# A change to a kernel

A Trainium2 kernel in raw Bass. Each change is traced through the code before it is run; then its result is given, and at the end why.

## The inputs

From the reference program:

~~~python
D_MODEL = 2048
BATCH = 1
SEQ = 256
DEPTH = 1
DEC_BATCH = 8
DEC_SEQ = 4
PAST_LEN = 2048
PAGE_SIZE = 128
ATT_HEADS = 8
KV_HEADS = 2
HEAD_DIM = 128
GROUP = ATT_HEADS // KV_HEADS
ROT_DIM = HEAD_DIM // 4
ROPE_THETA = 500000.0
IDX_HEADS = 16
IDX_DIM = 64
IDX_ROT_DIM = IDX_DIM // 4
IDX_SCALE = (IDX_HEADS ** -0.5) * (IDX_DIM ** -0.5)
TOPK_MAX = 256
Q_BLOCK = 128
SSM_WIDTH = 512
SSM_GROUP = 16
SSM_GROUPS = SSM_WIDTH // SSM_GROUP
SSM_STATE = 64
D_FF = 5504
CONV_W = 3
PLE_DIM = 256
EPS = 1e-6
ATT_Q_W = ATT_HEADS * HEAD_DIM
ATT_KV_W = KV_HEADS * HEAD_DIM
IDX_Q_W = IDX_HEADS * IDX_DIM
IN_SIZES = (ATT_Q_W, ATT_KV_W, ATT_KV_W, IDX_Q_W, IDX_DIM, IDX_HEADS, SSM_WIDTH, D_MODEL, D_MODEL)
IN_SPLITS = tuple(int(s) for s in np.cumsum(IN_SIZES)[:-1])
IN_WIDTH = int(sum(IN_SIZES))
kernel_name = "dsa_s5_gated_hybrid_step"
F32 = jnp.float32
~~~

The reference program's inputs, by name, type and shape:

~~~text
x_prompt: float32 [1, 256, 2048]
x_sample: float32 [8, 4, 2048]
cache_k: float32 [1, 160, 128, 2, 128]
cache_v: float32 [1, 160, 128, 2, 128]
cache_idx_k: float32 [1, 160, 128, 64]
state_ssm_re: float32 [1, 8, 32, 64]
state_ssm_im: float32 [1, 8, 32, 64]
state_conv: float32 [1, 8, 2, 11008]
page_table: int32 [8, 16]
p_prompt: float32 [1, 1, 256, 256]
p_sample: float32 [1, 8, 4, 256]
g_mix: float32 [1, 2048]
w_in: float32 [1, 2048, 7248]
g_q: float32 [1, 128]
g_k: float32 [1, 128]
ssm_a_re: float32 [1, 32, 64]
ssm_a_im: float32 [1, 32, 64]
ssm_log_dt: float32 [1, 32]
ssm_b_re: float32 [1, 32, 64, 16]
ssm_b_im: float32 [1, 32, 64, 16]
ssm_c_re: float32 [1, 32, 16, 64]
ssm_c_im: float32 [1, 32, 16, 64]
ssm_d: float32 [1, 512]
w_glu: float32 [1, 512, 512]
w_att_br: float32 [1, 1024, 2048]
w_ssm_br: float32 [1, 512, 2048]
w_o: float32 [1, 2048, 2048]
g_ffn: float32 [1, 2048]
w_up: float32 [1, 2048, 11008]
conv_w: float32 [1, 3, 11008]
conv_b: float32 [1, 11008]
w_down: float32 [1, 5504, 2048]
w_ple: float32 [1, 256, 2048]
g_ple: float32 [1, 2048]
g_pg: float32 [1, 2048]
w_pg: float32 [1, 2048, 2048]
~~~

## The kernel

This version passes the check below. Parts that the changes do not touch are left out, as marked.

~~~python
from contextlib import ExitStack
import numpy as np
import concourse.bass as bass
from concourse import mybir
# ... lines 5 to 10 stand in the diff
P = 128
D = 2048
TP = 256
NB, TQ = 8, 4
TS = NB * TQ
NT = TP + TS
# ... lines 17 to 19 left out
KD = D // P
HEADS, KVH, HD = 8, 2, 128
# ... lines 22 to 25 left out
G_SSM, C_SSM, N_SSM = 32, 16, 64
W_SSM = G_SSM * C_SSM
SPAIR = G_SSM // 2
FF = 5504
FT = FF // P
FG = 8
# ... lines 32 to 38 left out
C_Q, C_K, C_V, C_IQ, C_IK, C_U, C_GA = 0, 1024, 1280, 1536, 2560, 2640, 3152
EXT_S = 2 + TP
EXT = EXT_S + NB * (TQ + 2)
CONVN = EXT - 2
R_MIX, R_FFN, R_PG, R_PLE, R_DT, R_ARE, R_AIM, R_GQ, R_GK, R_D = 0, 16, 32, 48, 64, 80, 96, 112, 113, 114
R_ALL = R_D + W_SSM // P
# ... lines 45 to 51 stand in the diff
    f = np.float32
    pos = np.concatenate([np.arange(TP), np.tile(PAST + np.arange(TQ), NB)]).astype(f)
    def rope(width, rot, heads):
        half = rot // 2
# ... lines 56 to 60 left out
        turn = np.zeros((width, width))
# ... lines 62 to 77 left out
    off = np.zeros((TS, NB, TQ), f)
# ... lines 79 to 104 left out
class Steps:
    def __init__(self, eng, sem):
        self.eng, self.sem, self.n, self.off = eng, sem, 0, None
    def mark(self, ins):
        ins.then_inc(self.sem, 1)
        self.n += 1
        return self.n
    def wait(self):
        self.eng.wait_ge(self.sem, self.n if self.off is None else self.off + self.n)
    def link(self, ins):
        self.mark(ins)
        self.wait()
    def begin(self, i, per):
        self.base, self.per = self.n, per
        self.off = i * per
    def end(self, times):
        assert self.n - self.base == self.per, (self.n - self.base, self.per)
        self.off = None
        self.n = self.base + self.per * times
class Stream:
# ... lines 125 to 130 stand in the diff
        v = 16 * ((self.c + j) // self.SLOTS + 1)
        return v if self.off is None else self.off * (16 // self.SLOTS) + v
    def count(self, j=0):
        v = self.c + j + 1
        return v if self.off is None else self.off + v
    def begin(self, i, per):
        assert per % self.SLOTS == 0
        self.base, self.per, self.off = self.c, per, i * per
    def end(self, times):
        assert self.c - self.base == self.per
        self.off = None
        self.c = self.base + self.per * times
UNITS = {}
# ... lines 144 to 148 left out
    UNITS[_name] = _n
# ... lines 150 to 159 left out
class Pairs:
    def __init__(self):
        self.s, self.n, self.off = 0, [0, 0], None
    def before(self):
        v = self.n[self.s]
        return v if self.off is None else self.off + v
    def step(self):
        self.n[self.s] += 1
        self.s ^= 1
    def begin(self, i, per):
        self.base, self.per, self.off, self.s0 = list(self.n), per, i * per, self.s
    def end(self, times):
        assert self.s == self.s0 and all(x - y == self.per for x, y in zip(self.n, self.base))
        self.off, self.n = None, [x + self.per * times for x in self.base]
def build(nc, a, o):
    ctx = ExitStack()
    with ctx:
        def sb(name, shape, dt=F32):
# ... lines 178 to 194 stand in the diff
        rowsb = sb("rowsb", [TS, 2, P], BF16)
        headsel = sb("headsel", [80, P])
        wmask = sb("wmask", [P, 2 * NB, TS])
        small = sb("small", [R_ALL, P])
        cols = sb("cols", [P, R_ALL])
        convT = sb("convT", [P, 2 * FT, 20])
        tok = sb("tok", [P, 3, 512 + 80])
        sc = sb("sc", [P, 64])
        rstd = sb("rstd", [P, 2, NT])
# ... lines 204 to 221 stand in the diff
        out = [sem(f"products_out{s}") for s in range(2)]
# ... lines 223 to 225 left out
        consts_in, x_in, conv_in, small_in = sem("consts_in"), sem("x_in"), sem("conv_in"), sem("small_in")
        table_in, table_ready = sem("table_in"), sem("table_ready")
        idx_in = [sem(f"idx_keys_in{s}") for s in range(2)]
        x_ready = sem("x_transposed")
        squares, squares_used = sem("squares_ready"), sem("squares_used")
        var_ready, rstd_ready = sem("variance_ready"), sem("rstd_ready")
        normed = sem("normed")
        a_out = sem("projections_out")
        head_normed, roped, tok_ready = sem("head_normed"), sem("roped"), sem("tok_ready")
# ... lines 235 to 242 left out
        y_ready, z_ready, glu_ready = sem("y_ready"), sem("z_ready"), sem("glu_ready")
# ... lines 244 to 248 left out
        qz_ready, os_ready, o_ready = sem("qz_ready"), sem("os_ready"), sem("o_ready")
        k_used, v_used, s_free = sem("k_used"), sem("v_used"), sem("s_free")
        merged, x_step = sem("merged"), sem("residual_ready")
# ... lines 252 to 256 left out
        stored, state_stored = sem("stored"), sem("state_rows_stored")
# ... lines 258 to 270 left out
        def col(r):
            return cols[:, r:r + 1]
        def rows(tt):
            return P if tt < 2 else TS
# ... lines 275 to 281 stand in the diff
        relu = fo[:, 0:2048].rearrange("p (r n) -> p r n", r=4)
# ... lines 283 to 303 left out
        sg = fh[:, 1152:2304].rearrange("p (k t) -> p k t", k=4)
# ... lines 305 to 315 left out
        ext = fg[:, 0:1224].rearrange("p (e s n) -> p e s n", e=2, s=2)
# ... lines 317 to 323 stand in the diff
        sig = fg[:, 4608:5760].rearrange("p (e k t) -> p e k t", e=2, k=2)
# ... lines 325 to 327 left out
        w_in = a["w_in"][0]
        KC = KD // 2
        def load(sp, st, src, n):
# ... lines 331 to 333 left out
            sp.dma_start(ring[:, st.slot(), 0:k * n].rearrange("p (k n) -> p k n", n=n),
                         src.rearrange("(k p) n -> p k n", p=P)).then_inc(landed[st.slot()], 16)
            st.c += 1
        def load_pair(sp, st, w, c0, width=256):
            for kc in range(2):
                load(sp, st, w[kc * KC * P:(kc + 1) * KC * P, bass.ds(c0, width)], width)
        def products(pe, st, pr, rhs, widths, chunks=2, kt=KC):
# ... lines 341 to 356 stand in the diff
            st.c += chunks
# ... lines 358 to 366 left out
        def ffn(eng, st, pr, up, down, more=()):
            counted = ((st, 48),) + (((pr, 16),) if pr else ()) + tuple(more)
            for j in range(FG):
                up(j, 0, j)
            with eng.Fori(0, 2) as i:
                for x, per in counted:
                    x.begin(i, per)
                for gg in range(2):
                    for j in range(FG):
                        up(i * 16 + (FG * (1 + gg) + j), (1 + gg) % 2, j)
                    down(i * 16 + FG * gg, gg, FG)
            for x, _ in counted:
                x.end(2)
            for j in range(FT - 5 * FG):
                up(5 * FG + j, 1, j)
            down(4 * FG, 0, FG)
            down(5 * FG, 1, FT - 5 * FG)
# ... lines 384 to 390 stand in the diff
            for j in range(2):
# ... lines 392 to 399 left out
            for dst, t0, n in conv_at:
                w = slice(t0 * P, (t0 + n) * P)
                sp.dma_start(dst[0:16, 0:n * P], a["state_conv"][0].rearrange("b r n -> (b r) n")[:, w]).then_inc(conv_in, 16)
                sp.dma_start(dst[16:19, 0:n * P], a["conv_w"][0][:, w]).then_inc(conv_in, 16)
# ... lines 404 to 425 stand in the diff
                for d in range(2):
                    sp.dma_start(craw[:, :, r, d, :], a[f"ssm_c_{part}"][0].rearrange("(q r) c n -> (r c) q n", r=8)).then_inc(ssm_in, 16)
                sp.dma_start(ini_raw[:, r], a[f"state_ssm_{part}"][0].rearrange("b (j g) n -> (b j) (g n)", g=2)).then_inc(ssm_in, 16)
            sp.wait_ge(used, C_GLU)
# ... lines 430 to 471 left out
            sp.wait_ge(stored, 9 * 16)
# ... lines 473 to 475 left out
            for s in range(2):
# ... lines 477 to 482 stand in the diff
            rows16 = a["cache_idx_k"][0].rearrange("n (r j) d -> (n r) (j d)", j=SLOT)
# ... lines 484 to 493 stand in the diff
            pool.wait_ge(params, 1)
# ... lines 495 to 520 left out
            for half in range(2):
# ... lines 522 to 525 left out
                for b in range(4 * half, 4 * half + 4):
                    if b >= 2:
                        pool.wait_ge(pv_done, b - 1)
# ... lines 529 to 542 stand in the diff
# ... lines 543 to 546 left out
# ... lines 547 to 555 stand in the diff
            for j in range(12):
                if j < 10:
                    if j >= 4:
                        act.wait_ge(squares_used, 4 + j - 3)
                    nc.scalar.activation(oT[:, j % 4, :], qkvT[:, j, :], ACT.Square).then_inc(squares, 1)
# ... lines 561 to 568 left out
            for n in range(16 + 24):
# ... lines 570 to 576 left out
# ... lines 577 to 590 stand in the diff
            act.wait_ge(params_in, 2)
            nc.scalar.activation(ssmv[:, 12:14, :], ssmv[:, 10:12, :], ACT.Sin, scale=TURN).then_inc(act_params, 1)
# ... lines 593 to 597 left out
            for q in range(4):
                act.wait_ge(y_ready, q + 1)
                nc.scalar.activation(uT[:, q, :], yt[:, q, :], ACT.Gelu_apprx_tanh).then_inc(z_ready, 1)
# ... lines 601 to 606 stand in the diff
# ... lines 607 to 623 left out
            for half in range(2):
# ... lines 625 to 639 left out
                for b in range(4 * half, 4 * half + 4):
                    t0 = TP + b * TQ
                    for g in range(2):
# ... lines 643 to 645 left out
                        if k % 2 == 0:
                            act.wait_ge(k_filled, k + 1)
                            ins = nc.scalar.copy(oT[:, g * 4:g * 4 + 4, t0:t0 + TQ],
                                                 ps[:, 0, g * 48:g * 48 + 16].rearrange("p (r t) -> p r t", t=TQ))
                            if g:
# ... lines 651 to 663 stand in the diff
                src = ps[:, 2 * s:2 * s + 2, :]
                nc.scalar.copy(ext[:, e, :, 2:2 + TP], src[:, :, 0:TP])
                nc.scalar.copy(ext[:, e, :, EXT_S:EXT].rearrange("p s (b t) -> p s b t", b=NB)[:, :, :, 2:2 + TQ],
                               src[:, :, TP:NT].rearrange("p s (b t) -> p s b t", b=NB)).then_inc(out[s], 1)
                act.wait_ge(out[s], pr.before() + 1)
                act.sem_inc(ext_ready, 1)
                st.c += 2
# ... lines 671 to 706 stand in the diff
            v = Steps(ve, vec)
            V = nc.vector
# ... lines 709 to 724 stand in the diff
            for n, (_, t0, k) in enumerate(conv_at):
# ... lines 726 to 729 left out
            for n in range(12):
# ... lines 731 to 733 left out
                V.tensor_copy(xT[:, 4 * q:4 * q + 4, j * P:j * P + w],
# ... lines 735 to 743 stand in the diff
            V.tensor_copy(ikT[0:80, :], ps[0:80, 0, 0:NT]).then_inc(out[0], 1)
# ... lines 745 to 778 left out
            def rope(m, x, cos, sin, n=P):
                ve.wait_ge(filled, m + 1)
                V.tensor_tensor(rstd[0:n, 0, :], x, ropes[0:n, cos, :], ALU.mult)
                v.link(V.tensor_tensor(rstd[0:n, 1, :], ps[0:n, bank(m), 0:NT], ropes[0:n, sin, :], ALU.mult))
# ... lines 783 to 788 stand in the diff
                rope(UNITS["ropei"] + j, iqT[:, j, :], 2, 3)
# ... lines 790 to 987 left out
            for n in range(2):
                _, free = pr.s, out[pr.s]
# ... lines 990 to 997 stand in the diff
# ... lines 998 to 1034 left out
            for half in range(2):
# ... lines 1036 to 1055 left out
                for b in range(4 * half, 4 * half + 4):
# ... lines 1057 to 1063 left out
                    if k % 2:
                        ve.wait_ge(k_filled, k + 1)
                        for g in range(2):
                            ins = V.tensor_copy(oT[:, g * 4:g * 4 + 4, t0:t0 + TQ],
                                                ps[:, 1, g * 48:g * 48 + 16].rearrange("p (r t) -> p r t", t=TQ))
# ... lines 1069 to 1082 stand in the diff
                for n in range(2):
                    src, free = taken(ve, st, pr)
                    x = xT[:, bass.ds(i * 4 + 2 * n, 2), :]
                    V.tensor_tensor(x, x, src, ALU.add).then_inc(free, 1)
            st.end(4)
            pr.end(4)
# ... lines 1089 to 1095 stand in the diff
            cout_s = cout[:, :, :, 2:18].rearrange("p s f (b t) -> p s f b t", b=NB)
            gl_s = gl[:, :, EXT_S:EXT].rearrange("p e (b t) -> p e b t", b=NB)
            cv_s = cv[:, :, 1, EXT_S:EXT].rearrange("p e (b t) -> p e b t", b=NB)
            def up(t, g, j):
# ... lines 1100 to 1116 left out
                for s in range(2):
                    v.mark(V.tensor_copy(cout_s[:, s, one].rearrange("p o b t -> p (o b) t"), ext_s[:, e, s, :, TQ:TQ + 2]))
# ... lines 1119 to 1127 stand in the diff
            def down(t, g, k):
                for n in range(8):
                    src, free = taken(ve, st, pr, 1)
                    x = xT[:, 2 * n:2 * n + 2, :]
                    V.tensor_tensor(x, x, src, ALU.add).then_inc(free, 1)
# ... lines 1133 to 1150 left out
            for n in range(8):
                s = pr.s
                ve.wait_ge(ple_filled, n + 1)
                V.tensor_copy(pl[:, 2 * n:2 * n + 2, :], ps[:, 2 * s:2 * s + 2, 0:NT]).then_inc(out[s], 1)
                pr.step()
# ... lines 1156 to 1162 stand in the diff
            ve.wait_ge(freed[m % 4], m // 4 + 1)
# ... lines 1164 to 1187 left out
        def _(pe):
            st, pr = Stream(), Pairs()
            T = nc.tensor
            def square_sum(m, base):
# ... lines 1192 to 1198 left out
                        mm.then_inc(squares_used, 1)
# ... lines 1200 to 1206 stand in the diff
# ... lines 1207 to 1215 left out
            for n in range(12):
# ... lines 1217 to 1221 left out
                                     ident[0:w, 0:w])
# ... lines 1223 to 1237 stand in the diff
                m = UNITS["qkn"] + j
                fill_wait(pe, m)
                pe.wait_ge(squares, 4 + j + 1)
                T.matmul(ps[:, bank(m), 0:NT], ones, oT[:, j % 4, :], start=True, stop=True).then_inc(filled, 1)
# ... lines 1242 to 1306 left out
            with pe.Fori(0, 8) as i:
# ... lines 1308 to 1314 stand in the diff
            for n in range(2):
# ... lines 1316 to 1356 left out
            T.transpose(ps[0:32, bank(m), 0:P], ssmv[:, 20:22, :].rearrange("p r j -> p (r j)"), ident).then_inc(filled, 1)
# ... lines 1358 to 1360 left out
                mm = T.transpose(ps[:, bank(m + 1), r * P:(r + 1) * P], src, ident)
# ... lines 1362 to 1368 stand in the diff
# ... lines 1369 to 1400 left out
            for half in range(2):
# ... lines 1402 to 1444 left out
                for b in range(4 * half, 4 * half + 4):
# ... lines 1446 to 1450 left out
                    T.matmul(dst, spN[:, c], tok[0:TS, 2, 256:512], start=False, stop=True).then_inc(pv_done, 1)
                    s = turn()
                    pe.wait_ge(os_ready, b + 1)
                    for g in range(2):
# ... lines 1455 to 1479 stand in the diff
            pe.wait_ge(normed, 2)
            def up(t, g, j):
# ... lines 1482 to 1498 stand in the diff
                fill_wait(pe, m)
# ... lines 1500 to 1512 left out
            for n in range(8):
# ... lines 1514 to 1522 left out
                if n % 4 == 3:
# ... lines 1524 to 1529 stand in the diff
            with pe.Fori(0, 4) as i:
# ... lines 1531 to 1537 stand in the diff
            for n in range(12):
# ... lines 1539 to 1565 left out
    for name, shape, _ in OUTPUTS:
# ... lines 1567 to 1570 left out
~~~

## The check

Each version is built for the chip and then run in the instruction-level simulator with its race detector on. The run must end, and the outputs must be finite and agree with the reference within bounds. A version can fail by a data race, a semaphore race, a deadlock, NaN or inf, wrong values, a read of memory that it has not written, or a refusal by the build. The simulator fills memory that was never written with NaN and refuses most reads of bytes that still belong to an earlier tile.

## Change 1, to the kernel above

~~~diff
--- before.py
+++ after.py
@@ -5,6 +5,7 @@
 from concourse.alu_op_type import AluOpType as ALU
 ACT = mybir.ActivationFunctionType
 F32 = mybir.dt.float32
+F32R = mybir.dt.float32r
 BF16 = mybir.dt.bfloat16
 I32 = mybir.dt.int32
 AX = mybir.AxisListType.X
@@ -45,7 +46,7 @@
 TURN = 2 * np.pi
 TURN_HI = 6.28125
 TURN_LO = float(TURN - 6.28125)
-UP_STEPS = 2 + 2 + 4 + 3 + 2
+UP_STEPS = 2 + 2 + 4 + 3 + 3
 COARSE = 6144.0
 HALF = 0.4999999
 def constants():
@@ -125,6 +126,9 @@
     SLOTS = 4
     def __init__(self):
         self.c, self.off = 0, None
+        self.whole = 0
+    def split(self, j=0):
+        return self.count(j) - self.whole
     def slot(self, j=0):
         return (self.c + j) % self.SLOTS
     def landed(self, j=0):
@@ -178,17 +182,44 @@
             return ctx.enter_context(nc.sbuf_tensor(name, shape, dt))
         def sem(name):
             return ctx.enter_context(nc.semaphore(name))
-        xT = sb("xT", [P, KD, NT])
-        hT = sb("hT", [P, KD, NT])
-        gates = sb("gates", [P, 2 * KD, NT])
-        qkvT = sb("qkvT", [P, 12, NT])
-        iqT = sb("iqT", [P, 8, NT])
+        def both(name, n):
+            with nc.sbuf_tensor(name, [P, n], F32) as plain:
+                pass
+            return plain, sb(name + "_r", [P, n], F32R)
+        def area(x, lo, shape):
+            n = int(np.prod(shape))
+            names = "abcd"[:len(shape)]
+            return x[:, lo:lo + n].rearrange(f"p ({' '.join(names)}) -> p {' '.join(names)}",
+                                             **dict(zip(names, shape)))
+        fx, rx = both("x", KD * NT)
+        fh, rh = both("h", KD * NT)
+        fg, rg = both("g", 2 * KD * NT)
+        fq, rq = both("q", 20 * NT)
+        fw, rw = both("w", 2 * 2052 + 4 * NT)
+        fr, rr = both("ring", Stream.SLOTS * 2048)
+        highs = sb("highs", [P, 2, 2048], F32R)
+        xT = area(fx, 0, (KD, NT))
+        gates = area(fg, 0, (2 * KD, NT))
+        qkvT = area(fq, 0, (12, NT))
+        iqT = area(fq, 12 * NT, (8, NT))
+        work = area(fw, 0, (2, 2052))
+        uT = area(fw, 2 * 2052, (4, NT))
+        ring = area(fr, 0, (Stream.SLOTS, 2048))
+        lows = area(rr, 0, (Stream.SLOTS, 2048))
+        h_hi = area(rh, 0, (KD, NT))
+        h_lo0 = area(rx, 0, (KD, NT))
+        h_lo = area(rw, 0, (KD, NT))
+        ssmv = area(fx, 8 * NT, (28, SPAIR))
+        norm_tmp = area(fq, 0, (2, 4 * NT))
+        o_hi, o_lo = area(rh, 0, (HEADS, NT)), area(rh, HEADS * NT, (HEADS, NT))
+        z_hi, z_lo = area(rx, 0, (4, NT)), area(rx, 4 * NT, (4, NT))
+        m_lo, m_hi = area(rg, 0, (KD, NT)), area(rg, KD * NT, (KD, NT))
+        acts_hi, acts_lo = area(rg, 3140, (2, FG, NT)), area(rq, 0, (2, FG, NT))
+        x_saved = nc.dram_tensor("x_saved", (P, KD * NT), F32).ap()
+        oT = sb("oT", [P, HEADS, NT])
         ikT = sb("ikT", [P, NT])
         ik2 = sb("ik2", [P, NT])
-        uT = sb("uT", [P, 4, NT])
-        ring = sb("ring", [P, Stream.SLOTS, 2048])
         mats = sb("mats", [P, 4, P])
-        ropes = sb("ropes", [P, 4, NT])
         causal = sb("causal", [P, 2, TP])
         cnew = sb("cnew", [TS, TQ + TS])
         rowsf = sb("rowsf", [TS, 2, P])
@@ -204,18 +235,11 @@
         pidx = sb("pidx", [P, NB], I32)
         pidf = sb("pidf", [P, NB])
         csub = sb("csub", [P, 1])
-        oT = sb("oT", [P, HEADS, NT])
-        work = sb("work", [P, 2, 2052])
         pscore = sb("pscore", [P, 2, 2, TP])
         selb = sb("selb", [TS, PAST + TS], BF16)
-        ssmv = sb("ssmv", [P, 28, SPAIR])
-        cout = sb("cout", [P, 2, FT, 18])
         ident, turn_q, turn_i, ones = (mats[:, k, :] for k in range(4))
-        fg = gates[:].rearrange("p k t -> p (k t)")
-        fh = hT[:].rearrange("p k t -> p (k t)")
-        fr = ring[:].rearrange("p s n -> p (s n)")
-        fw = work[:].rearrange("p a n -> p (a n)")
-        fq = qkvT[:].rearrange("p k t -> p (k t)")
+        ropes = area(fg, 0, (4, NT))
+        cout = tok[:].rearrange("p a b -> p (a b)")[:, 0:36 * FT].rearrange("p (s f r) -> p s f r", s=2, f=FT)
         ps = ctx.enter_context(nc.psum_tensor("ps", [P, 8, 512], F32))
         landed = [sem(f"weights_landed{s}") for s in range(Stream.SLOTS)]
         used = sem("weights_used")
@@ -275,7 +299,7 @@
         conv_at = [(fw[:, 0:3072], 0, 24), (fg[:, 6144:9216], 24, 24), (fq[:, 0:3072], 48, 24), (fh[:, 0:1792], 72, 14)]
         xn = fg[:, 0:6144].rearrange("p (j n) -> p j n", j=3)
         fo = oT[:].rearrange("p k t -> p (k t)")
-        fi = iqT[:].rearrange("p k t -> p (k t)")
+        fi = fq[:, 12 * NT:20 * NT]
         idx_raw = fw[:, 0:4096].rearrange("p (b j n) -> p b j n", b=4, j=8)
         idxT = fg[:, 0:8192].rearrange("p (b n) -> p b n", b=NB)
         qb = fg[:, 8192:9216].rearrange("p (b n) -> p b n", b=NB)
@@ -317,7 +341,12 @@
         cv = fg[:, 1224:2448].rearrange("p (e s n) -> p e s n", e=2, s=2)
         gl = fg[:, 2448:3060].rearrange("p (e n) -> p e n", e=2)
         taps = fg[:, 3060:3140].rearrange("p (e s n) -> p e s n", e=2, s=2)
-        acts = fg[:, 3140:7748].rearrange("p (e k t) -> p e k t", e=2, k=FG)
+        act_tmp = fg[:, 7748:8324].rearrange("p (e t) -> p e t", e=2)
+        hi_ready, lo_ready = sem("high_parts_ready"), sem("low_parts_ready")
+        h_tmp, h_high = sem("h_ready_to_split"), sem("h_high_ready")
+        x_stored, x_back, ropes_in = sem("x_stored"), sem("x_back"), sem("ropes_in")
+        o_high, o_split, z_high, z_split = sem("o_high"), sem("o_split"), sem("z_high"), sem("z_split")
+        m_sum, m_high, a_high, a_sum = sem("merged_sum"), sem("merged_high"), sem("act_high"), sem("act_product")
         pn = fw[:, 0:768].rearrange("p (j n) -> p j n", j=3)
         pT = fw[:, 768:1344].rearrange("p (k t) -> p k t", k=2)
         pl = fg[:, 0:4608].rearrange("p (k t) -> p k t", k=KD)
@@ -341,16 +370,40 @@
             if pr.off is not None or pr.n[pr.s] > 0:
                 pe.wait_ge(out[pr.s], pr.before())
             for kc in range(chunks):
-                pe.wait_ge(landed[st.slot()], st.landed())
-                w = ring[:, st.slot(), 0:kt * sum(widths)].rearrange("p (k n) -> p k n", k=kt)
-                for n, width in enumerate(widths):
-                    for k in range(kt):
-                        mm = nc.tensor.matmul(ps[0:width, 2 * pr.s + n, 0:NT], w[:, k, n * P:n * P + width],
-                                              rhs[:, kc * kt + k, :], start=(kc == 0 and k == 0),
-                                              stop=(kc == chunks - 1 and k == kt - 1))
-                mm.then_inc(used, 1)
-                st.c += 1
+                chunk(pe, st, [(2 * pr.s + n, width) for n, width in enumerate(widths)], rhs, kc * kt, kt,
+                      kc == 0, kc == chunks - 1)
             pr.step()
+        def chunk(pe, st, cols_, rhs, k0, kt, first, last):
+            hi, lo = rhs
+            total = sum(width for _, width in cols_)
+            def tile(x, k, n, width):
+                c = k * total + n * P
+                return x[:, c:c + width]
+            pe.wait_ge(hi_ready, st.split())
+            for n, (b, width) in enumerate(cols_):
+                for k in range(kt):
+                    w = tile(highs[:, st.c % 2], k, n, width)
+                    for x in (hi, lo):
+                        nc.tensor.matmul(ps[0:width, b, 0:NT], w, x[:, k0 + k, :], start=(first and k == 0 and x is hi),
+                                         stop=False, skip_group_check=True)
+            pe.wait_ge(lo_ready, st.split())
+            for n, (b, width) in enumerate(cols_):
+                for k in range(kt):
+                    mm = nc.tensor.matmul(ps[0:width, b, 0:NT], tile(lows[:, st.slot()], k, n, width), hi[:, k0 + k, :],
+                                          start=False, stop=(last and k == kt - 1), skip_group_check=True)
+            mm.then_inc(used, 1)
+            st.c += 1
+        def split_high(act, st, n=2048):
+            act.wait_ge(landed[st.slot()], st.landed())
+            if st.off is not None or st.c >= 2:
+                act.wait_ge(used, st.count() - 2)
+            nc.scalar.copy(highs[:, st.c % 2, 0:n], ring[:, st.slot(), 0:n]).then_inc(hi_ready, 1)
+            st.c += 1
+        def split_low(pool, st, n=2048):
+            pool.wait_ge(hi_ready, st.split())
+            nc.gpsimd.tensor_tensor(lows[:, st.slot(), 0:n], ring[:, st.slot(), 0:n], highs[:, st.c % 2, 0:n].bitcast(F32),
+                                    ALU.subtract).then_inc(lo_ready, 1)
+            st.c += 1
         def taken(eng, st, pr, chunks=2):
             s = pr.s
             eng.wait_ge(used, st.count(chunks - 1))
@@ -384,7 +437,7 @@
         @block.sync
         def _(sp):
             st = Stream()
-            for dst, src in ((mats[:], a["c_mats"]), (ropes[:], a["c_rope"]), (causal[:], a["c_causal"]),
+            for dst, src in ((mats[:], a["c_mats"]), (causal[:], a["c_causal"]),
                              (cnew[:], a["c_new"]), (rowsf[:], a["c_rows"]), (headsel[:], a["c_heads"]),
                              (wmask[:], a["c_wmask"]), (csub[:], a["c_sub"])):
                 sp.dma_start(dst, src).then_inc(consts_in, 16)
@@ -404,22 +457,24 @@
                 sp.dma_start(dst[19:20, 0:n * P], a["conv_b"][:, w]).then_inc(conv_in, 16)
             for kc in range(2):
                 load(sp, st, w_in[kc * KC * P:(kc + 1) * KC * P, C_IK:C_U], C_U - C_IK)
-            for n in range(2):
-                load_pair(sp, st, w_in, C_U + n * 256)
+            load_pair(sp, st, w_in, C_U)
+            sp.wait_ge(x_ready, 12)
+            sp.dma_start(x_saved, fx[:]).then_inc(x_stored, 16)
+            sp.dma_start(ropes, a["c_rope"]).then_inc(ropes_in, 16)
+            load_pair(sp, st, w_in, C_U + 256)
             for c0, times in ((C_IQ, 2), (C_Q, 3), (C_GA, 8)):
                 with sp.Fori(0, times) as i:
                     st.begin(i, 4)
                     for n in range(2):
                         load_pair(sp, st, w_in, i * 512 + (c0 + n * 256))
                 st.end(times)
-                if c0 == C_Q:
-                    sp.wait_ge(tok_ready, 6)
-                    for tt in range(3):
-                        n = rows(tt)
-                        g = "prompt" if tt < 2 else "sample"
-                        r0 = tt * P if tt < 2 else 0
-                        for name, lo, w in (("k", 0, 256), ("v", 256, 256), ("idx_k", 512, 64)):
-                            sp.dma_start(o[f"{name}_{g}"][r0:r0 + n, :], tok[0:n, tt, lo:lo + w]).then_inc(stored, 16)
+            sp.wait_ge(tok_ready, 6)
+            for tt in range(3):
+                n = rows(tt)
+                g = "prompt" if tt < 2 else "sample"
+                r0 = tt * P if tt < 2 else 0
+                for name, lo, w in (("k", 0, 256), ("v", 256, 256), ("idx_k", 512, 64)):
+                    sp.dma_start(o[f"{name}_{g}"][r0:r0 + n, :], tok[0:n, tt, lo:lo + w]).then_inc(stored, 16)
             sp.wait_ge(sb_ready, 1)
             for r, part in enumerate(("re", "im")):
                 sp.dma_start(braw[:, r], a[f"ssm_b_{part}"][0].rearrange("(j g) n c -> (g n) j c", g=2)).then_inc(ssm_in, 16)
@@ -477,6 +532,7 @@
                 sp.wait_ge(y_stored[s], 16 * (2 - s))
         @block.gpsimd
         def _(pool):
+            st = Stream()
             for b in range(NB):
                 pool.dma_start(pidx[:, b:b + 1], a["page_table"][b].unsqueeze(1).unsqueeze(1).to_broadcast([NPAGE, 8, 1])).then_inc(table_in, 16)
             pool.wait_ge(table_ready, 1)
@@ -484,10 +540,24 @@
             pool.wait_ge(freed[0], 1)
             for b in range(NB):
                 if b == 4:
+                    for n in (640, 640) + 4 * (2048,):
+                        split_low(pool, st, n)
+                    with pool.Fori(0, 5) as i:
+                        st.begin(i, 4)
+                        for _ in range(4):
+                            split_low(pool, st)
+                    st.end(5)
                     pool.wait_ge(filled, UNITS["idx"] + 8)
                 nc.gpsimd.indirect_dma_start(fw[:, b % 4 * 1024:(b % 4 + 1) * 1024], None, rows16,
                                              bass.IndirectOffsetOnAxis(ap=pidx[:, b:b + 1], axis=0)
                                              ).then_inc(idx_in[b // 4], 16)
+            with pool.Fori(0, 8) as i:
+                st.begin(i, 4)
+                for _ in range(4):
+                    split_low(pool, st)
+            st.end(8)
+            st.c += 2
+            st.whole += 2
             pl_ = Steps(pool, pool_steps)
             G = nc.gpsimd
             x, r = rest
@@ -529,14 +599,33 @@
                     if b == 4 * half + 1:
                         pool.wait_ge(s_scored, half + 1)
                     gather(fr[:, b % 2 * 4096:(b % 2 + 1) * 4096], rows_v, b, v_in[b % 2])
+            with pool.Fori(0, 4) as i:
+                st.begin(i, 4)
+                for n in (2048, 1024, 2048, 1024):
+                    split_low(pool, st, n)
+            st.end(4)
+            with pool.Fori(0, 4 + 31) as i:
+                st.begin(i, 4)
+                for _ in range(4):
+                    split_low(pool, st)
+            st.end(4 + 31)
+            for n in 2 * (2048,) + 8 * ((FT - 5 * FG) * 256,):
+                split_low(pool, st, n)
+            st.c += 2
+            st.whole += 2
             for n in range(11):
                 pool.wait_ge(c_turned, min(2 * n + 2, 22))
                 w = min(1024, 2 * FF - n * 1024)
                 pool.dma_start(o["conv_prompt"][:, n * 1024:n * 1024 + w], crow[0:2, n % 3, 0:w]).then_inc(c_stored[n % 3], 16)
                 pool.dma_start(o["conv_sample"][:, n * 1024:n * 1024 + w], crow[2:18, n % 3, 0:w]).then_inc(c_stored[n % 3], 16)
+            with pool.Fori(0, 4) as i:
+                st.begin(i, 4)
+                for _ in range(4):
+                    split_low(pool, st)
+            st.end(4)
         @block.scalar
         def _(act):
-            st, pr = Stream(), Pairs()
+            st, pr, ahead = Stream(), Pairs(), Stream()
             sq = fo.rearrange("p (s n) -> p s n", s=2)
             def square_x(base):
                 for q in range(4):
@@ -547,9 +636,23 @@
             def root(n, x):
                 act.wait_ge(var_ready, n)
                 nc.scalar.activation(x, x, ACT.Sqrt).then_inc(rstd_ready, 1)
+            def h_highs(nth):
+                for q in range(4):
+                    act.wait_ge(h_tmp, nth * 4 + q + 1)
+                    nc.scalar.copy(rh[:, q * 4 * NT:(q + 1) * 4 * NT], norm_tmp[:, q % 2, :]).then_inc(h_high, 1)
             act.wait_ge(x_ready, 12)
             square_x(0)
             root(1, rstd[:, 0, :])
+            h_highs(0)
+            for n in (640, 640) + 4 * (2048,):
+                split_high(act, ahead, n)
+            with act.Fori(0, 5) as i:
+                ahead.begin(i, 4)
+                for _ in range(4):
+                    split_high(act, ahead)
+            ahead.end(5)
+            for _ in range(2):
+                split_high(act, ahead)
             for name in ("ikw", "u", "iq", "qkv"):
                 walk(st, pr, name)
             act.wait_ge(a_out, 4)
@@ -577,14 +680,22 @@
                 nc.scalar.activation(relu[:, n % 4, 0:w], ps[:, bank(m), 0:w], ACT.Relu).then_inc(freed[m % 4], 1)
                 act.wait_ge(freed[m % 4], m // 4 + 1)
                 act.sem_inc(relu_ready, 1)
-            with act.Fori(0, 8) as i:
-                st.begin(i, 4)
-                pr.begin(i, 1)
+            def gate_pairs(i, last):
                 for n in range(2):
+                    if not (last and n):
+                        for _ in range(2):
+                            split_high(act, ahead)
                     src, free = taken(act, st, pr)
                     nc.scalar.activation(gates[:, bass.ds(i * 4 + 2 * n, 2), :], src, ACT.Sigmoid).then_inc(free, 1)
-            st.end(8)
-            pr.end(8)
+            with act.Fori(0, 7) as i:
+                for x, per in ((ahead, 4), (st, 4), (pr, 1)):
+                    x.begin(i, per)
+                gate_pairs(i, False)
+            for x in (ahead, st, pr):
+                x.end(7)
+            gate_pairs(7, True)
+            assert ahead.c == st.c
+            ahead.c += 2
             nc.scalar.activation(ssmv[:, 0, :], cols[:, R_DT:R_DT + SPAIR], ACT.Exp).then_inc(act_params, 1)
             act.wait_ge(params_in, 1)
             nc.scalar.activation(ssmv[:, 3, :], ssmv[:, 1, :], ACT.Exp).then_inc(act_params, 1)
@@ -601,6 +712,8 @@
             for n in range(2):
                 src, free = taken(act, st, pr, 1)
                 nc.scalar.activation(sg[:, 2 * n:2 * n + 2, :], src, ACT.Sigmoid).then_inc(free, 1)
+            act.wait_ge(glu_ready, 1)
+            nc.scalar.copy(rx[:, 0:4 * NT], fw[:, 4104:4104 + 4 * NT]).then_inc(z_high, 1)
             U = UNITS["pa"]
             scale = HD ** -0.5
             for i in range(16):
@@ -651,13 +764,32 @@
                                 ins.then_inc(k_freed[0], 1)
             act.wait_ge(k_freed[0], (kk.k + 1) // 2)
             act.sem_inc(o_ready, 1)
+            act.wait_ge(o_ready, 2)
+            nc.scalar.copy(rh[:, 0:HEADS * NT], fo).then_inc(o_high, 1)
+            for n in (2048, 1024):
+                split_high(act, ahead, n)
+            for n in range(8):
+                for w in (2048, 1024) if n < 7 else (2048, 2048):
+                    split_high(act, ahead, w)
+                act.wait_ge(m_sum, n + 1)
+                nc.scalar.copy(m_hi[:, 2 * n:2 * n + 2, :], gates[:, 2 * n:2 * n + 2, :]).then_inc(m_high, 1)
+            act.wait_ge(merged, 8)
+            act.dma_start(fx[:], x_saved).then_inc(x_back, 16)
+            with act.Fori(0, 4) as i:
+                ahead.begin(i, 4)
+                for _ in range(4):
+                    split_high(act, ahead)
+            ahead.end(4)
             st.c += 16
             walk(st, pr, "w_o")
             act.wait_ge(x_step, 1)
             square_x(14)
             root(12, rstd[:, 0, :])
+            h_highs(1)
             def up(t, g, j):
                 s, e = pr.s, pr.s
+                for _ in range(2):
+                    split_high(act, ahead)
                 act.wait_ge(used, st.count(1))
                 if pr.off is not None or j >= 2 or g:
                     act.wait_ge(conv_ready, t - 1)
@@ -671,36 +803,51 @@
                 pr.step()
                 act.wait_ge(conv_ready, t + 1)
                 nc.scalar.activation(gl[:, e, 0:CONVN], cv[:, e, 0, 0:CONVN], ACT.Gelu_apprx_tanh).then_inc(gelu_ready, 1)
+                act.wait_ge(a_sum, t + 1)
+                nc.scalar.copy(acts_hi[:, g, j, :], act_tmp[:, e, :]).then_inc(a_high, 1)
             def skip_down(t, g, k):
-                for _ in range(8):
+                last = k < FG
+                for n in range(8):
+                    if not (last and n >= 6):
+                        split_high(act, ahead, k * 256 if last else 2048)
                     st.c += 1
                     pr.step()
-            act.wait_ge(x_step, 1)
-            ffn(act, st, pr, up, skip_down)
+            ffn(act, st, pr, up, skip_down, ((ahead, 48),))
+            assert ahead.c == st.c
+            ahead.c += 2
             act.wait_ge(x_step, 2)
             square_x(18)
             root(13, rstd[:, 0, :])
+            h_highs(2)
             act.wait_ge(ple_out, 8)
             for q in range(4):
                 if q >= 2:
                     act.wait_ge(squares_used, 22 + q - 1)
                 nc.scalar.activation(sq[:, q % 2, :], pl[:, 4 * q:4 * q + 4, :].rearrange("p k t -> p (k t)"),
                                      ACT.Square).then_inc(squares, 1)
+            for _ in range(2):
+                split_high(act, ahead)
             root(14, rstd[:, 1, :])
             for _ in range(8):
                 pr.step()
             st.c += 2
-            with act.Fori(0, 4) as i:
-                st.begin(i, 4)
-                pr.begin(i, 1)
+            def pg_pairs(i, last):
                 for n in range(2):
+                    if not (last and n):
+                        for _ in range(2):
+                            split_high(act, ahead)
                     src, free = taken(act, st, pr)
                     act.wait_ge(ple_ready, i * 2 + (1 + n))
                     nc.scalar.activation(sig[:, n, :, :], src, ACT.Sigmoid).then_inc(free, 1)
-                    act.wait_ge(free, pr.n[pr.s ^ 1] + i)
+                    act.wait_ge(free, pr.n[pr.s ^ 1] + (0 if pr.off is None else i))
                     act.sem_inc(sig_ready, 1)
-            st.end(4)
-            pr.end(4)
+            with act.Fori(0, 3) as i:
+                for x, per in ((ahead, 4), (st, 4), (pr, 1)):
+                    x.begin(i, per)
+                pg_pairs(i, False)
+            for x in (ahead, st, pr):
+                x.end(3)
+            pg_pairs(3, True)
         @block.vector
         def _(ve):
             st, pr = Stream(), Pairs()
@@ -709,16 +856,26 @@
             def evac(m, dst, src):
                 ve.wait_ge(filled, m + 1)
                 V.tensor_copy(dst, src).then_inc(freed[m % 4], 1)
-            def norm_x(m, nth, row):
+            def norm_x(m, nth, row, turn, low):
                 ve.wait_ge(filled, m + 1)
                 V.tensor_scalar(rstd[:, 0, :], ps[:, bank(m), 0:NT], 1.0 / D, EPS, ALU.mult, ALU.add).then_inc(freed[m % 4], 1)
                 ve.wait_ge(freed[m % 4], m // 4 + 1)
                 ve.sem_inc(var_ready, 1)
                 ve.wait_ge(rstd_ready, nth)
                 v.link(V.reciprocal(rstd[:, 0, :], rstd[:, 0, :]))
-                for k in range(KD):
-                    ins = V.scalar_tensor_tensor(hT[:, k, :], xT[:, k, :], col(row + k), rstd[:, 0, :], ALU.mult, ALU.mult)
-                ins.then_inc(normed, 1)
+                for q in range(5):
+                    if q < 4:
+                        v.wait()
+                        for k in range(4 * q, 4 * q + 4):
+                            ins = V.scalar_tensor_tensor(norm_tmp[:, q % 2, k % 4 * NT:(k % 4 + 1) * NT], xT[:, k, :], col(row + k),
+                                                         rstd[:, 0, :], ALU.mult, ALU.mult)
+                        ins.then_inc(h_tmp, 1)
+                    if q:
+                        w = slice((q - 1) * 4 * NT, q * 4 * NT)
+                        ve.wait_ge(h_high, 4 * turn + q)
+                        v.mark(V.tensor_tensor(low[:, w], norm_tmp[:, (q - 1) % 2, :], rh[:, w].bitcast(F32), ALU.subtract))
+                v.wait()
+                ve.sem_inc(normed, 1)
             ve.wait_ge(small_in, 160)
             V.tensor_copy(small[R_DT:R_DT + SPAIR, :].rearrange("j (g n) -> j g n", g=2),
                           dt_raw.unsqueeze(2).to_broadcast([SPAIR, 2, N_SSM])).then_inc(small_ready, 1)
@@ -735,9 +892,10 @@
                               ps[:, bank(m), 0:4 * w].rearrange("p (k t) -> p k t", k=4)).then_inc(freed[m % 4], 1)
                 ve.wait_ge(freed[m % 4], m // 4 + 1)
                 ve.sem_inc(x_ready, 1)
-            norm_x(UNITS["norm0"], 1, R_MIX)
+            ve.wait_ge(x_stored, 16)
+            norm_x(UNITS["norm0"], 1, R_MIX, 0, rx)
             ve.wait_ge(table_in, 128)
-            ve.wait_ge(consts_in, 128)
+            ve.wait_ge(consts_in, 112)
             v.link(V.tensor_scalar(pidf[:], pidx[:], 8.0, csub[:, 0:1], ALU.mult, ALU.add))
             V.tensor_copy(pidx[:], pidf[:]).then_inc(table_ready, 1)
             ve.wait_ge(used, st.count(1))
@@ -783,6 +941,7 @@
                 V.tensor_tensor(x, rstd[0:n, 0, :], rstd[0:n, 1, :], ALU.add).then_inc(freed[m % 4], 1)
                 ve.wait_ge(freed[m % 4], m // 4 + 1)
                 ve.sem_inc(roped, 1)
+            ve.wait_ge(ropes_in, 16)
             for j in range(10):
                 rope(UNITS["ropeq"] + j, qkvT[:, j, :], 0, 1)
             for j in range(8):
@@ -990,8 +1149,10 @@
                 st.c += 1
                 pr.step()
                 ve.wait_ge(free, pr.n[pr.s ^ 1])
-            v.link(V.tensor_tensor(uT[:], uT[:], sg, ALU.mult))
+            v.link(V.tensor_tensor(uT, uT, sg, ALU.mult))
             ve.sem_inc(glu_ready, 1)
+            ve.wait_ge(z_high, 1)
+            V.tensor_tensor(z_lo, uT, z_hi.bitcast(F32), ALU.subtract).then_inc(z_split, 1)
             U = UNITS["pa"]
             def scores(i):
                 m = U if i == 0 else U + 3 * i - 2
@@ -1069,14 +1230,21 @@
                         ins.then_inc(k_freed[1], 1)
             ve.wait_ge(k_freed[1], kk.k // 2)
             ve.sem_inc(o_ready, 1)
+            ve.wait_ge(o_high, 1)
+            V.tensor_tensor(o_lo, oT[:], o_hi.bitcast(F32), ALU.subtract).then_inc(o_split, 1)
             for n in range(8):
                 s = n % 2
                 ve.wait_ge(used, st.count(1))
                 t0, t1_ = gates[:, 2 * n:2 * n + 2, :], gates[:, KD + 2 * n:KD + 2 * n + 2, :]
                 v.mark(V.tensor_tensor(t0, t0, ps[:, 4 * s:4 * s + 2, 0:NT], ALU.mult))
                 v.link(V.tensor_tensor(t1_, t1_, ps[:, 4 * s + 2:4 * s + 4, 0:NT], ALU.mult))
-                V.tensor_tensor(t0, t0, t1_, ALU.add).then_inc(merged, 1)
+                v.link(V.tensor_tensor(t0, t0, t1_, ALU.add))
+                ve.sem_inc(m_sum, 1)
+                ve.wait_ge(m_high, n + 1)
+                k = slice(2 * n, 2 * n + 2)
+                V.tensor_tensor(m_lo[:, k, :], t0, m_hi[:, k, :].bitcast(F32), ALU.subtract).then_inc(merged, 1)
                 st.c += 2
+            ve.wait_ge(x_back, 16)
             with ve.Fori(0, 4) as i:
                 st.begin(i, 4)
                 pr.begin(i, 1)
@@ -1089,7 +1257,8 @@
             for s in range(2):
                 ve.wait_ge(out[s], pr.n[s])
             ve.sem_inc(x_step, 1)
-            norm_x(UNITS["norm1"], 12, R_FFN)
+            norm_x(UNITS["norm1"], 12, R_FFN, 1, rw)
+            ve.wait_ge(stored, 9 * 16)
             conv_cols = convT[:].rearrange("p (s f) r -> p s f r", s=2)
             v.mark(V.memset(ext[:, :, :, 0:2], 0.0))
             ext_s = ext[:, :, :, EXT_S:EXT].rearrange("p e s (b t) -> p e s b t", b=NB)
@@ -1119,9 +1288,12 @@
                 v.wait()
                 ve.sem_inc(conv_ready, 1)
                 ve.wait_ge(gelu_ready, t + 1)
-                v.mark(V.tensor_tensor(acts[:, g, j, 0:TP], gl[:, e, 0:TP], cv[:, e, 1, 0:TP], ALU.mult))
-                v.link(V.tensor_tensor(acts[:, g, j, TP:NT].rearrange("p (b t) -> p b t", b=NB), gl_s[:, e, :, 0:TQ],
+                v.mark(V.tensor_tensor(act_tmp[:, e, 0:TP], gl[:, e, 0:TP], cv[:, e, 1, 0:TP], ALU.mult))
+                v.link(V.tensor_tensor(act_tmp[:, e, TP:NT].rearrange("p (b t) -> p b t", b=NB), gl_s[:, e, :, 0:TQ],
                                        cv_s[:, e, :, 0:TQ], ALU.mult))
+                ve.sem_inc(a_sum, 1)
+                ve.wait_ge(a_high, t + 1)
+                v.link(V.tensor_tensor(acts_lo[:, g, j, :], act_tmp[:, e, :], acts_hi[:, g, j, :].bitcast(F32), ALU.subtract))
                 ve.sem_inc(act_ready, 1)
                 st.c += 2
                 pr.step()
@@ -1156,7 +1328,7 @@
                 ve.wait_ge(out[s], pr.n[s])
                 ve.sem_inc(ple_out, 1)
             st.c += 2
-            norm_x(UNITS["norm2"], 13, R_PG)
+            norm_x(UNITS["norm2"], 13, R_PG, 2, rw)
             m = UNITS["norm3"]
             ve.wait_ge(filled, m + 1)
             V.tensor_scalar(rstd[:, 1, :], ps[:, bank(m), 0:NT], 1.0 / D, EPS, ALU.mult, ALU.add).then_inc(freed[m % 4], 1)
@@ -1200,7 +1372,7 @@
                 mm.then_inc(filled, 1)
                 pe.wait_ge(filled, m + 1)
                 pe.sem_inc(squares_used, 1)
-            pe.wait_ge(consts_in, 128)
+            pe.wait_ge(consts_in, 112)
             pe.wait_ge(conv_in, 16 * 12)
             for n, (src, t0, k) in enumerate(conv_at):
                 m = UNITS["conv"] + n
@@ -1223,15 +1395,15 @@
                 mm.then_inc(filled, 1)
             square_sum(UNITS["norm0"], 0)
             pe.wait_ge(normed, 1)
-            products(pe, st, pr, hT, [C_U - C_IK])
+            products(pe, st, pr, (h_hi, h_lo0), [C_U - C_IK])
             for n in range(2):
-                products(pe, st, pr, hT, [P, P])
+                products(pe, st, pr, (h_hi, h_lo0), [P, P])
             for times in (2, 3):
                 with pe.Fori(0, times) as i:
                     st.begin(i, 4)
                     pr.begin(i, 1)
                     for n in range(2):
-                        products(pe, st, pr, hT, [P, P])
+                        products(pe, st, pr, (h_hi, h_lo0), [P, P])
                 st.end(times)
                 pr.end(times)
             for j in range(10):
@@ -1308,7 +1480,7 @@
                 st.begin(i, 4)
                 pr.begin(i, 1)
                 for n in range(2):
-                    products(pe, st, pr, hT, [P, P])
+                    products(pe, st, pr, (h_hi, h_lo0), [P, P])
             st.end(8)
             pr.end(8)
             pe.wait_ge(ssm_tabs, 1)
@@ -1362,7 +1534,17 @@
             mm.then_inc(filled, 1)
             pe.wait_ge(z_ready, 4)
             for n in range(2):
-                products(pe, st, pr, uT, [P, P], 1, 4)
+                pe.wait_ge(out[pr.s], pr.before())
+                pe.wait_ge(landed[st.slot()], st.landed())
+                w = ring[:, st.slot(), 0:1024].rearrange("p (k n) -> p k n", k=4)
+                for c in range(2):
+                    for k in range(4):
+                        mm = T.matmul(ps[:, 2 * pr.s + c, 0:NT], w[:, k, c * P:(c + 1) * P], uT[:, k, :], start=(k == 0),
+                                      stop=(k == 3))
+                mm.then_inc(used, 1)
+                st.c += 1
+                pr.step()
+            st.whole += 2
             U = UNITS["pa"]
             def scores(i):
                 m = U if i == 0 else U + 3 * i - 2
@@ -1455,25 +1637,20 @@
                         mm = T.transpose(ps[:, s, g * 32:g * 32 + 32], os_[:, g * P:(g + 1) * P], ident[0:TS, 0:TS])
                     mm.then_inc(k_filled, 1)
             pe.wait_ge(o_ready, 2)
-            pe.wait_ge(glu_ready, 1)
+            pe.wait_ge(o_split, 1)
+            pe.wait_ge(z_split, 1)
             for n in range(8):
                 s = n % 2
                 if n >= 2:
                     pe.wait_ge(merged, n - 1)
-                for kt, rhs, b0 in ((8, oT, 4 * s), (4, uT, 4 * s + 2)):
-                    pe.wait_ge(landed[st.slot()], st.landed())
-                    w = ring[:, st.slot(), 0:kt * 256].rearrange("p (k n) -> p k n", k=kt)
-                    for c in range(2):
-                        for k in range(kt):
-                            mm = T.matmul(ps[:, b0 + c, 0:NT], w[:, k, c * P:(c + 1) * P], rhs[:, k, :], start=(k == 0), stop=(k == kt - 1))
-                    mm.then_inc(used, 1)
-                    st.c += 1
+                for kt, rhs, b0 in ((8, (o_hi, o_lo), 4 * s), (4, (z_hi, z_lo), 4 * s + 2)):
+                    chunk(pe, st, [(b0, P), (b0 + 1, P)], rhs, 0, kt, True, True)
             pe.wait_ge(merged, 8)
             with pe.Fori(0, 4) as i:
                 st.begin(i, 4)
                 pr.begin(i, 1)
                 for n in range(2):
-                    products(pe, st, pr, gates, [P, P])
+                    products(pe, st, pr, (m_hi, m_lo), [P, P])
             st.end(4)
             pr.end(4)
             square_sum(UNITS["norm1"], 14)
@@ -1482,17 +1659,12 @@
                 if pr.off is not None or pr.n[pr.s] > 0:
                     pe.wait_ge(out[pr.s], pr.before())
                 for half in range(2):
-                    pe.wait_ge(landed[st.slot()], st.landed())
-                    for k in range(KD):
-                        mm = T.matmul(ps[:, 2 * pr.s + half, 0:NT], ring[:, st.slot(), k * P:(k + 1) * P], hT[:, k, :],
-                                      start=(k == 0), stop=(k == KD - 1))
-                    mm.then_inc(used, 1)
-                    st.c += 1
+                    chunk(pe, st, [(2 * pr.s + half, P)], (h_hi, h_lo), 0, KD, True, True)
                 pr.step()
             def down(t, g, k):
                 pe.wait_ge(act_ready, t + k)
                 for n in range(8):
-                    products(pe, st, pr, acts[:, g], [P, P], 1, k)
+                    products(pe, st, pr, (acts_hi[:, g], acts_lo[:, g]), [P, P], 1, k)
             ffn(pe, st, pr, up, down)
             for n in range(22):
                 m = UNITS["cout"] + n
@@ -1524,6 +1696,7 @@
                     pe.wait_ge(ple_filled, n + 1)
                     pe.sem_inc(used, 1)
                     st.c += 1
+            st.whole += 2
             square_sum(UNITS["norm2"], 18)
             square_sum(UNITS["norm3"], 22)
             pe.wait_ge(normed, 3)
@@ -1531,7 +1704,7 @@
                 st.begin(i, 4)
                 pr.begin(i, 1)
                 for n in range(2):
-                    products(pe, st, pr, hT, [P, P])
+                    products(pe, st, pr, (h_hi, h_lo), [P, P])
             st.end(4)
             pr.end(4)
             pe.wait_ge(ple_ready, 10)
~~~

### Trace

1. Hunks in order.
 - `F32R` is added; `UP_STEPS` goes from 13 to 14; `Stream` gains `whole` and `split`.
 - SBUF: `both` makes an F32 name and an F32R name for x, h, g, q, w and ring. `highs` is new. `ropes` moves into fg, `ssmv` into fx, `uT` into fw, `cout` into `tok`.
 - New semaphores, `act_tmp`, `chunk`, `split_high` (ACT) and `split_low` (Pool).
 - SP: x goes to `x_saved`, ropes load late, token stores follow the gate loads.
 - Pool: low splits between gathers and stores.
 - ACT: stream `ahead`, `h_highs`, high copies of z, o, merged and acts, and the x reload.
 - VE: `norm_x` in quarters, low parts by subtraction, waits on `x_stored`, `ropes_in`, `x_back`, `stored`.
 - PE: (hi, lo) operands, plain GLU products, `whole += 2` twice.

2. Space, in floats per partition. Large: 4608+4608+9216+5760+5256+8192+4096+2304 = 44040. Then ikT and ik2 576, mats 512, causal 512, cnew 36, rowsf 256, rowsb 128, headsel 128, wmask 512, small 128, cols 118, convT 1720, tok 1776, sc 64, rstd 576, pidx/pidf/csub 17, pscore 1024, selb 1040. The sum is 53163 floats, 212652 bytes. Rounding cols, cnew and csub to 32 bytes adds 52, giving 212704. The Trainium skill's SBUF page gives about 208 KiB usable, 212992 bytes. It fits with 288 bytes left, provided that "about" is exact and each pair shares one address. The latter rests on the freed allocation being reused at once.

3. Area bounds. `h_lo` needs 4608 of fw's 5256. `uT` is 4104..5256. `z_lo` is rx 1152..2304 and `ssmv` starts at 2304. `acts_hi` is 3140..7748 and `act_tmp` 7748..8324. `acts_lo` needs 4608 of 5760. `cout` is 36*43 = 1548 of tok's 1776. None overlaps wrongly.

4. First norm. Is x destroyed before it is saved or read? VE runs `ve.wait_ge(x_stored, 16)` first. At q=1 it writes rx quarter 0, whose xT was read at q=0. ACT's squares precede `rstd` through PE. `norm_tmp[0]` is rewritten at q=2 after `h_high` reached 1 and after `v.wait()` covered the subtraction of q=1. `v.wait()` before `ve.sem_inc(normed, 1)` covers the last low part.

5. Split handshake. For chunk c ACT waits for `landed` and for `used >= c-1`, so `highs[c%2]` was released by chunk c-2; PE's wait on `lo_ready` means Pool had read it too. Pool overwrites the ring slot after `hi_ready`, so ACT's read is done. PE's first pass reads highs and its second reads lows; `used` then releases the slot to SP. Each bank starts once, at `first and k == 0 and x is hi`, and the other matmuls accumulate in PE order, as the PSUM page requires.

6. Counts before GLU. Chunks: 2+4+8+12 = 26, then 32 gates. ACT: 6+20+2 = 28, then 7*4+2 = 30, giving 58. Pool: 26, then 32. The first widths are 8*80 = 640. ACT's c=27 needs `used >= 26`, all of it projections. Could ACT starve their evacuation? The printed `ikT` copy is on VE; the `u`, `iq` and `qkv` evacuations are in lines left out, and ACT only `walk`s those names.

7. GLU leaves two chunks whole. ACT does `ahead.c += 2` (60), Pool and PE set `whole` to 2. PE's next `split()` is 61-2 = 59, matching the 59th high. The second `whole += 2` follows the PLE weights on both engines.

8. Merge. ACT splits 2, then two per n; at n=7 it takes `(2048, 2048)`, the first w_o chunks: 18. PE at n=2 waits `merged >= 1` before reusing banks 0 to 3. ACT copies `t0` into `m_hi`, over `t1_`, which the linked add has already consumed; `m_lo` overwrites `t0` after `m_high`. Then x is reloaded after `merged` 8, when PE has finished with z, and VE waits for `x_back`.

9. FFN. Chunks are 86+48 = 134. Pool: 31*4+2+8 = 134. ACT: a lead of 2, plus 86, 40 and 6 = 134, so `assert ahead.c == st.c` holds. VE's `up` gains one link, so 14 is right.

10. Widths with a lead of two. In `down(4*FG, 0, FG)`, n=6 and 7 split with width 2048, yet those chunks belong to the last down, where only 3*256 = 768 landed. Does ACT read unwritten bytes? Columns 768..2047 hold lows from four chunks earlier, written by Pool and ordered through `used`, SP and `landed`. PE and Pool use only 0..767. Harmless.

11. Activations. `act_tmp[:, e]` is reused two tiles later, after VE waited for `a_high`. `acts_hi` of a group is rewritten only after VE passed that group's `down`, which waited for `used`, and then raised `a_sum`. At `t`, ACT needs `a_sum >= t+1`, which VE raises without needing `a_high` of the same tile, so there is no cycle.

12. Tail. Gated PLE: 2+3*4+2 = 16 highs, Pool 16. In the peeled turn `pr.n` already includes three turns, so adding 0 is right. Pool's conv stores come before its splits and depend only on `c_turned`.

13. Moved names. ropes lands after `x_ready` 12, when xn has been read; VE waits for `ropes_in`. `consts_in` is now 7 DMAs, 112. cout is protected by `stored` 144. The conv store rows `crow`, the PLE row loads into fw and the idxT evacuation are in lines left out. Whether `norm_tmp`, `h_lo` or ropes meets one of them cannot be settled here.

14. Legality. The F32R operands are written through an F32R name by ACT, VE or Pool before PE reads them, and subtractions read them by `bitcast(F32)`. GPSIMD touches SBUF only. The ACT reload is plain HWDGE. Three product terms keep nearly fp32 accuracy.

15. Weighing. Every printed count and order closes. The riskiest new access is Pool's in-place write of `lows` over `ring`, closed by `pool.wait_ge(hi_ready, st.split())` and PE's `mm.then_inc(used, 1)`. What remains is the 288-byte space margin and the unseen aliases of fw, fq and fg, where a race would be the likeliest fault. The forecast is a pass.

Verdict before the run: it passes the check (chance of passing: 66 in 100).

### Result

The version read memory that it had not written, or went out of bounds.

~~~text
RuntimeError: Attempt to read data for sbuf tensor ring (id: 16) accessed memory that's potentially conflicting with
  - ring_r (line 182, 
~~~

## Trying a fix

Step 10 names this fault but calls it harmless: ACT's 2048-wide reads through `ring` include columns whose last writer is `ring_r`, the conflict reported; the message is cut after line 182. Both early splits need width 768. The printed merge and PLE leads show no such mismatch.

~~~diff
--- before.py
+++ after.py
@@ -810,5 +810,6 @@
                 for n in range(8):
                     if not (last and n >= 6):
-                        split_high(act, ahead, k * 256 if last else 2048)
+                        short = ahead.off is None and (last or n >= 6)
+                        split_high(act, ahead, (FT - 5 * FG) * 256 if short else 2048)
                     st.c += 1
                     pr.step()
~~~

Outside the loop, `ahead.off` is None, so n=6 and 7 of `down(4 * FG, 0, FG)` and the six splits of the last down all take 768, the eight widths Pool uses. Inside the loop the width stays 2048. Counts, semaphores and space are unchanged. The remaining risk is a later fault hidden by this one, in the PLE tail, where aliases of fw and fg sit in left-out lines. A pass is likelier than not. Chance of passing: 77 in 100.

The patched version passed the check.

The run confirms that the two early splits were the only reads that the check refused; the patched version was not run on a chip. The patch cures the fault: ACT now copies just the 768 columns that SP loads for those chunks. It adds no wait and gives up no overlap and no part of the change. No other place to mend shows in the printed lines.

## Why change 1 failed

The deciding rule is in the section on the check: most reads of bytes that still belong to an earlier tile are refused, whether or not the value is used later. Before the change these bytes belonged to the one tensor `ring`, and `products` read only `0:kt * sum(widths)` of a slot.

By the code a chip would not be harmed: `used`, SP's reload and `landed` order the accesses, and Pool and PE use only columns 0 to 767. SP's wait for `used` before the reload is not among the printed lines of `load`, so this ordering rests in part on lines left out. The patch thus removes a read that the check refuses, and not a wrong value.

The trace in hindsight. Step 10 reached the exact place and then closed it wrongly. It wrote "Columns 768..2047 hold lows from four chunks earlier" and ended "Harmless." That answers whether the result is damaged, not whether the check allows the read, and the rule on earlier tiles was stated before the run. `both` makes `ring` and `ring_r` two tensors at one address, so the failure could be told from printed code.

Step 9's counts, 134 on both engines, are right, and step 15's "Every printed count and order closes" is not contradicted: the fault lies in a width and in which tensor owns the bytes, which are neither. Step 15 went wrong in "What remains is the 288-byte space margin and the unseen aliases", which left out the read of step 10, and in its forecast of a pass. The space sum of step 2 is not contradicted: the build placed the tensors and the simulator ran.

To carry over. When an engine runs ahead in a stream whose chunks vary in width, compare each call's width with the load of the chunk it will handle. With two tensor names over the same bytes, check under which name every byte read was last written, even if the value is never used.
